# A change to a kernel

A Trainium2 kernel in raw Bass. Each change is traced through the code before it is run; then its result is given, and at the end why.

## The inputs

From the reference program:

~~~python
D_MODEL = 1024
BATCH = 1
SEQ = 2048
DEPTH = 1
DEC_BATCH = 8
DEC_SEQ = 8
PAST_LEN = 4096
PAGE_SIZE = 128
SSM_WIDTH = D_MODEL // 2
SSM_GROUP = 16
N_SSM_GROUPS = SSM_WIDTH // SSM_GROUP
SSM_STATE = 64
ATTN_WIDTH = D_MODEL - SSM_WIDTH
HEAD_DIM = 64
N_HEADS = ATTN_WIDTH // HEAD_DIM
N_KV_HEADS = 2
GQA = N_HEADS // N_KV_HEADS
KV_WIDTH = N_KV_HEADS * HEAD_DIM
IN_WIDTH = SSM_WIDTH + ATTN_WIDTH + 2 * KV_WIDTH
WINDOW = 128
BLOCK = 128
NUM_BUCKETS = 32
MAX_DISTANCE = 128
N_EXPERT_GROUPS = 4
EXPERTS_PER_GROUP = 4
N_EXPERTS = N_EXPERT_GROUPS * EXPERTS_PER_GROUP
TOP_K = 2
D_EXPERT = 256
N_MOD = 6
EPS = 1e-6
NEG_INF = -1e30
kernel_name = "hymba_s5_swa_sink_hmoe_decode_step"
~~~

The reference program's inputs, by name, type and shape:

~~~text
x_prompt: float32 [1, 2048, 1024]
x_sample: float32 [8, 8, 1024]
cache_k: float32 [1, 8, 128, 2, 64]
cache_v: float32 [1, 8, 128, 2, 64]
state_ssm_re: float32 [1, 8, 32, 64]
state_ssm_im: float32 [1, 8, 32, 64]
c_prompt: float32 [1, 1024]
c_sample: float32 [8, 1024]
rel_bias_table: float32 [32, 8]
w_ada: float32 [1, 1024, 6144]
b_ada: float32 [1, 6144]
g_pre_mix: float32 [1, 1024]
g_post_mix: float32 [1, 1024]
g_pre_ffn: float32 [1, 1024]
g_post_ffn: float32 [1, 1024]
w_in: float32 [1, 1024, 1280]
ssm_lam_re: float32 [1, 32, 64]
ssm_lam_im: float32 [1, 32, 64]
ssm_log_dt: float32 [1, 32]
ssm_b_re: float32 [1, 32, 64, 16]
ssm_b_im: float32 [1, 32, 64, 16]
ssm_c_re: float32 [1, 32, 16, 64]
ssm_c_im: float32 [1, 32, 16, 64]
ssm_d: float32 [1, 512]
w_glu: float32 [1, 512, 512]
b_glu: float32 [1, 512]
attn_sinks: float32 [1, 8]
g_ssm_out: float32 [1, 512]
g_attn_out: float32 [1, 512]
w_out: float32 [1, 1024, 1024]
w_group_router: float32 [1, 1024, 4]
b_group_router: float32 [1, 4]
w_expert_router: float32 [1, 1024, 4, 4]
b_expert_router: float32 [1, 4, 4]
w_exp_gate: float32 [1, 16, 1024, 256]
w_exp_up: float32 [1, 16, 1024, 256]
w_exp_down: float32 [1, 16, 256, 1024]
~~~

## The kernel

This version passes the check below. Parts that the changes do not touch are left out, as marked.

~~~python
import math
from contextlib import ExitStack
import numpy as np
import concourse.bass as bass
from concourse import mybir
F32 = mybir.dt.float32
F32R = mybir.dt.float32r
BF16 = mybir.dt.bfloat16
I32 = mybir.dt.int32
U32 = mybir.dt.uint32
ALU = mybir.AluOpType
ACT = mybir.ActivationFunctionType
AX = mybir.AxisListType
P = 128
D = 1024
KD = D // P
# ... lines 17 to 20 left out
NT = NPT + 1
TOK = NT * P
SW = 512
AW = 512
# ... lines 25 to 30 left out
WIN = 128
NBUCKET = 32
NH, NKV, GQ = 8, 2, 4
NE, EPG, NEG_ = 16, 4, 4
DE = 256
# ... lines 36 to 56 left out
    def sb(self, name, shape, dt=F32):
        return self.stack.enter_context(self.nc.sbuf_tensor(f"{self.tag}_{name}", shape, dt))
# ... lines 59 to 74 left out
def three_products(nc, out, hi, lo, w_hi, w_lo, first, final):
    nc.tensor.matmul(out, hi, w_hi, start=first, stop=False)
    nc.tensor.matmul(out, hi, w_lo, start=False, stop=False)
    return nc.tensor.matmul(out, lo, w_hi, start=False, stop=final)
# ... lines 79 to 102 left out
def front(nc, T, top, cT):
    with Stage(nc, top, "fr") as s:
# ... lines 105 to 149 left out
        squared, meaned, rooted, rstd_ready, scaled = (s.sem(n) for n in ("squared", "meaned", "rooted", "rstd", "scaled"))
        hn_ready, t_done, moved_a, moved_v = s.sem("hn_ready"), s.sem("t_done"), s.sem("moved_a"), s.sem("moved_v")
        mm_done, out_a, out_v = s.sem("mm_done"), s.sem("out_a"), s.sem("out_v")
        reduced, sins, step, pstep, e_ready, singles = (s.sem(n) for n in ("reduced", "sins", "step", "pstep", "e_ready", "singles"))
# ... lines 154 to 264 left out
        def _(pool):
# ... lines 266 to 270 left out
            for h in range(2):
                at = 64 + 32 * h
# ... lines 273 to 445 left out
        def _(dve):
# ... lines 447 to 455 left out
            def norm(t):
                par = t % 2
                dve.wait_ge(squared, t + 1)
                vec.tensor_scalar(st[:, par, 1:2], st[:, par, 0:1], 1.0 / D, EPS, ALU.mult, ALU.add).then_inc(meaned, 1)
                dve.wait_ge(rooted, t + 1)
# ... lines 461 to 469 left out
            def move(t):
                for h in range(2):
                    part = slice(4 * h, 4 * h + 4)
                    dve.wait_ge(moved_a, t * 2 + h + 1)
                    vec.tensor_tensor(lo[:, t % 2, part, :], ps_t[:, h, :].rearrange("p (k n) -> p k n", k=4),
                                      hi[:, t % 2, part, :].bitcast(F32), ALU.subtract).then_inc(moved_v, 1)
# ... lines 476 to 621 left out
            def tables(c):
# ... lines 623 to 648 left out
                vec.tensor_tensor(R(b, "COS").rearrange("p g (a b) -> p g a b", a=16), x_, y_, ALU.subtract).then_inc(tab_v, 1)
# ... lines 650 to 691 left out
class AttentionBias:
    def __init__(self, s, banks):
        self.tab, self.wide, self.hot = s.sb("tab", [NBUCKET + 1, NH]), s.sb("wide", [NBUCKET + 1, NH, P]), s.sb("hot", [NBUCKET + 1, BW])
        self.rows, self.banks = s.sb("rows", [P, NH, BW]), banks
        self.loaded, self.masked, self.widened, self.done, self.moved = (s.sem(n) for n in ("tab_loaded", "masked", "widened", "bias_done", "bias_moved"))
    def load(self, sp, T):
        sp.dma_start(self.tab[0:NBUCKET, :], T["rel_bias_table"]).then_inc(self.loaded, 16)
        sp.dma_start(self.hot[:, :], T["onehot"]).then_inc(self.loaded, 16)
# ... lines 700 to 702 left out
    def widen_and_move(self, nc, dve):
        nc.vector.memset(self.tab[NBUCKET:NBUCKET + 1, :], MASKED).then_inc(self.masked, 1)
        dve.wait_ge(self.loaded, 32)
# ... lines 706 to 710 left out
    def spread(self, nc, pe):
        pe.wait_ge(self.widened, 1)
        for h in range(NH):
            if h >= 2:
                pe.wait_ge(self.moved, h - 1)
            nc.tensor.matmul(self.banks[h % 2][:, 0:BW], self.wide[:, h, :], self.hot[:, :], start=True, stop=True).then_inc(self.done, 1)
# ... lines 717 to 721 left out
        sb = held.sb
# ... lines 723 to 744 left out
def s5(nc, T, top, cT, first):
    with Stage(nc, top, "s5") as s:
# ... lines 747 to 753 left out
        A, B = s.sb("A", [P, 2, NCH + DB]), s.sb("B", [P, 2, NCH])
# ... lines 755 to 761 left out
        loaded, tail_in, bias_out = s.sem("loaded"), s.sem("tail_in"), s.sem("bias_out")
# ... lines 763 to 766 left out
        turned, added, g_ready, a_ready, b_ready, h_ready = (s.sem(n) for n in ("turned", "added", "g_ready", "a_ready", "b_ready", "h_ready"))
# ... lines 768 to 785 left out
        def _(sp):
# ... lines 787 to 805 left out
            sp.dma_start(us[:, :, :], usv).then_inc(loaded, 16)
            sp.dma_start(ident[:, :], T["ident"]).then_inc(loaded, 16)
# ... lines 808 to 852 left out
        def _(act):
            C = nc.scalar.activation
            def gather(g):
# ... lines 856 to 860 left out
                C(ug[:, q, 0:2, :].rearrange("p i (j c) -> p i j c", j=L), u[:, :, :, cols(g)], ACT.Copy).then_inc(ug_ready, 1)
                C(ug[0:DB, q, 2, :].rearrange("p (j c) -> p j c", j=L), us[:, :, cols(g)], ACT.Copy).then_inc(ug_ready, 1)
            def before(g):
# ... lines 864 to 866 left out
                C(A[:, g % 2, NCH:], R(g % U5, "H0"), ACT.Copy).then_inc(h_ready, 1)
            def out(g):
# ... lines 869 to 871 left out
                C(yT[:, g % 2, :], ps_v[:, 0:NCH + DB], ACT.Copy).then_inc(yT_ready, 1)
            def spread(g):
                act.wait_ge(y_flipped, g + 1)
                C(y[:, :, :, cols(g)], ps_y[:, 0:2 * P].rearrange("p (i j c) -> p i j c", i=2, j=L), ACT.Copy)
                C(ys[:, :, cols(g)], ps_y[0:DB, 2 * P:3 * P].rearrange("p (j c) -> p j c", j=L), ACT.Copy).then_inc(y_out, 1)
            act.wait_ge(loaded, 2 * 16)
# ... lines 878 to 888 left out
        def _(pe):
            bias.spread(nc, pe)
            pe.wait_ge(loaded, 2 * 16)
# ... lines 892 to 899 left out
            def contribute(g):
# ... lines 901 to 903 left out
                if g >= 2:
                    pe.wait_ge(turned, g * 3 - 3)
# ... lines 906 to 955 left out
        def _(pool):
# ... lines 957 to 963 left out
            for n, a, name in ((0, 0, "g_post_mix"), (1, 0, "g_pre_ffn"), (1, 2, "g_post_ffn")):
                for h in range(2):
                    at = 32 * (a + h)
                    pool.dma_start(gains[at:at + NRW, n, :], T[name][:, h * 512:(h + 1) * 512].partition_broadcast(NRW)).then_inc(consts, 16)
            for g in range(NG):
                par = g % 2
                pool.wait_ge(g_ready, g + 1)
# ... lines 971 to 978 left out
        def _(dve):
# ... lines 980 to 984 left out
            dve.wait_ge(loaded, 2 * 16)
# ... lines 986 to 991 left out
            def scan(g):
# ... lines 993 to 1000 left out
                vec.tensor_tensor(w1[:, par, :], ps_s[:, par, 0:NCH], cos, ALU.mult).then_inc(turned, 1)
                vec.tensor_tensor(w2[:, par, :], ps_w[:, par, 0:NCH], sin, ALU.mult).then_inc(turned, 1)
                vec.tensor_copy(ss[:, :, g:g + 1], ps_s[:, par, NCH:NCH + DB].unsqueeze(2)).then_inc(turned, 1)
                dve.wait_ge(turned, g * 3 + 3)
                vec.tensor_tensor(w1[:, par, :], w1[:, par, :], w2[:, par, :], ALU.add).then_inc(added, 1)
                dve.wait_ge(added, g + 1)
                vec.tensor_tensor_scan(G[:, par, :], r8[:, g:g + 1].broadcast_to([P, NCH]), w1[:, par, :], 0.0, ALU.mult, ALU.add).then_inc(g_ready, 1)
                dve.wait_ge(g_ready, g + 1)
# ... lines 1009 to 1030 left out
            dve.wait_ge(turned, 3 * NG)
# ... lines 1032 to 1037 left out
class MixingWeights:
    def __init__(self, held):
        sb = held.sb
# ... lines 1041 to 1063 left out
    def split(self, nc, pool, T):
# ... lines 1065 to 1068 left out
        for k in range(2 + KD):
# ... lines 1070 to 1072 left out
            nc.gpsimd.tensor_tensor(self.lo[:, k, :], self.raw[:, k % 2, :], self.hi[:, k, :].bitcast(F32), ALU.subtract).then_inc(self.rest, 1)
# ... lines 1074 to 1084 left out
def attention(nc, T, top, mw, first):
# ... lines 1086 to 1088 left out
    with Stage(nc, top, "at") as s:
# ... lines 1090 to 1094 left out
        mx, nm, ds = s.sb("mx", [P, 2, NH]), s.sb("nm", [P, 2, NH]), s.sb("ds", [P, 2, NH])
# ... lines 1096 to 1103 left out
        ps_s, ps_q, ps_t, ps_o = s.ps("ps_s", [P, 4, 512]), s.ps("ps_q", [P, 512]), s.ps("ps_t", [P, 2, 512]), s.ps("ps_o", [P, 512])
# ... lines 1105 to 1161 left out
        def _(act):
            A = nc.scalar.activation
            def queries(p):
# ... lines 1165 to 1171 left out
                else:
                    A(qT[:, ORDER[p] % 2, :, :].rearrange("p g n -> p (g n)"), ps_q[:, :], ACT.Copy, scale=HD ** -0.5).then_inc(q_moved, 1)
            def sums(p):
                if ORDER[p] != "S":
                    act.wait_ge(summed, DONE[p])
                    A(oT[:, :], ps_o[:, :], ACT.Copy).then_inc(o_moved, 1)
            def exps(p, half, kv):
# ... lines 1179 to 1186 left out
                if kv:
                    last.then_inc(exped, 1)
                if half and kv:
                    act.wait_ge(shifted, p + 1)
                    A(es[:, p % 2, :], ds[:, p % 2, :], ACT.Exp).then_inc(es_ready, 1)
            def probs(p, half):
                act.wait_ge(turned, 2 * p + half + 1)
                if ORDER[p] == "S":
                    n = 2 * half
                    A(s_pn[:, n, :], ps_t[0:DT, 0, P:2 * P], ACT.Copy)
                    A(s_pc[:, n, :], ps_t[:, 0, 0:P], ACT.Copy).then_inc(pt_a, 1)
                else:
                    b0, h = blocks_of(ORDER[p])[0], HEADS[half][0]
                    A(pT[:, b0:, h:h + 2, :], ps_t[:, 0, :].rearrange("p (h k n) -> p k h n", h=2, k=2)[:, b0:, :, :], ACT.Copy).then_inc(pt_a, 1)
# ... lines 1201 to 1221 left out
        def _(dve):
# ... lines 1223 to 1230 left out
            def maxima(p, half):
# ... lines 1232 to 1246 left out
                else:
                    k0 = WIN * blocks_of(ORDER[p])[0]
                    for h in HEADS[half]:
                        at = h % 2 * 2 * WIN
# ... lines 1251 to 1257 left out
                if half:
                    n, from_ = (NB, s_sink) if ORDER[p] == "S" else (NH, sink)
                    dve.wait_ge(negated, 2 * p + 2)
                    vec.tensor_tensor(ds[:, p % 2, 0:n], from_[:, :], nm[:, p % 2, 0:n], ALU.add).then_inc(shifted, 1)
            def probs(p, half):
                dve.wait_ge(turned, 2 * p + half + 1)
# ... lines 1264 to 1306 left out
        def _(pe):
# ... lines 1308 to 1336 left out
            def scores(p, half):
# ... lines 1338 to 1348 left out
                else:
                    t = ORDER[p]
                    k0 = WIN * blocks_of(t)[0]
                    for g in range(2):
                        for kv in range(NKV):
                            rows, h = slice(kv * HD, (kv + 1) * HD), kv * GQ + 2 * half + g
                            at = g * 2 * WIN
# ... lines 1356 to 1358 left out
            def turn(p, half):
                pe.wait_ge(exped, 2 * p + half + 1)
# ... lines 1361 to 1369 left out
                else:
                    for n, h in enumerate(HEADS[half]):
                        for k in blocks_of(ORDER[p]):
                            at = (n % 2 * 2 + k) * P
                            last = nc.tensor.transpose(ps_t[:, n // 2, at:at + P], sc[:, p % 2, h, k * WIN:(k + 1) * WIN], ident[:, :])
                last.then_inc(turned, 1)
            def attend(p, half):
# ... lines 1377 to 1389 left out
                else:
# ... lines 1391 to 1398 left out
                    if half:
                        last.then_inc(summed, 1)
# ... lines 1401 to 1429 left out
def mixing(nc, T, top, m, lg):
    with Stage(nc, top, "mx") as s:
        ident = s.sb("ident", [P, P])
        w_rt, b_glu, g_s, g_a, mod = m.w_rt, m.b_glu, m.g_s, m.g_a, m.mod
        y, at, x = s.sb("y", [P, 2, SW]), s.sb("at", [P, 2, AW]), s.sb("x", [P, 2, D])
# ... lines 1435 to 1447 left out
        S = {n: s.sem(n) for n in names}
# ... lines 1449 to 1458 left out
        def run(eng, step, pairs=HALF - 1):
# ... lines 1460 to 1471 left out
        def _(sp):
            def load_ya(u, first=False):
                if not first:
                    sp.wait_ge(S["hc_ready"], u.t - 1)
                if u.last:
                    for h in range(2):
                        rows = slice(h * NS, (h + 1) * NS)
                        sp.dma_start(y[rows, u.par, :], T["y"][SEQ:SEQ + NS, :]).then_inc(u.sem("in"), 16)
                        sp.dma_start(at[rows, u.par, :], T["attn"][SEQ:SEQ + NS, :]).then_inc(u.sem("in"), 16)
                else:
                    sp.dma_start(y[:, u.par, :].unsqueeze(1), yv[:, bass.ds(u.t, 1), :]).then_inc(u.sem("in"), 16)
                    sp.dma_start(at[:, u.par, :].unsqueeze(1), av[:, bass.ds(u.t, 1), :]).then_inc(u.sem("in"), 16)
            def load_x(u):
# ... lines 1485 to 1488 left out
                else:
                    sp.dma_start(x[:, u.par, :].unsqueeze(1), xp[:, bass.ds(u.t, 1), :]).then_inc(u.sem("x"), 16)
            def store(u):
                sp.wait_ge(S["hn_ready"], u.t + 1)
                sp.dma_start(x2v[:, bass.ds(u.t, 1), :], x[:, u.par, :].unsqueeze(1)).then_inc(u.sem("stx"), 16)
                sp.dma_start(hnv[:, bass.ds(u.t, 1), :], hn[:, u.par, :].unsqueeze(1)).then_inc(u.sem("sth"), 16)
            def step(before, tile, after, after2):
# ... lines 1496 to 1514 left out
        def _(pool):
# ... lines 1516 to 1531 left out
            def step(before, tile, after, after2):
# ... lines 1533 to 1540 left out
        def _(act):
# ... lines 1542 to 1547 left out
            def square_attn(u):
                A(j4[:, :], at[:, u.par, :], ACT.Square, accum_out=st[:, u.par, 5:6]).then_inc(S["ss5"], 1)
            def glu(u):
                act.wait_ge(S["glu_used"], u.t + 2)
                A(th2[:, :], gv[:, :], ACT.Tanh, scale=0.5).then_inc(S["th2_ready"], 1)
# ... lines 1553 to 1560 left out
            def move(u, dst, flipped, moved):
                act.wait_ge(S[flipped], u.t + 1)
                A(dst[:, 0:4, :], ps_t[:, 0, :].rearrange("p (k n) -> p k n", k=4), ACT.Copy).then_inc(S[moved], 1)
            def round_z(u):
                act.wait_ge(S["z_flipped"], u.t + 1)
                A(zT[:, :, :], ps_z[:, :].rearrange("p (k n) -> p k n", k=4), ACT.Copy).then_inc(S["z_hi"], 1)
            def round_h(u):
                act.wait_ge(S["h_flipped"], u.t + 1)
                for h in range(2):
                    A(hT[:, 4 * h:4 * h + 4, :], ps_t[:, h, :].rearrange("p (k n) -> p k n", k=4), ACT.Copy).then_inc(S["h_moved_a"], 1)
            def step(before, tile, after, after2):
# ... lines 1572 to 1599 left out
        def _(dve):
# ... lines 1601 to 1608 left out
            def move_z(u):
                dve.wait_ge(S["z_hi"], u.t + 1)
                vec.tensor_tensor(z_lo[:, :, :], ps_z[:, :].rearrange("p (k n) -> p k n", k=4), zT[:, :, :].bitcast(F32), ALU.subtract).then_inc(S["z_moved"], 1)
            def move_h(u):
                for h in range(2):
                    part = slice(4 * h, 4 * h + 4)
                    dve.wait_ge(S["h_moved_a"], u.t * 2 + h + 1)
                    vec.tensor_tensor(h_lo[:, part, :], ps_t[:, h, :].rearrange("p (k n) -> p k n", k=4), hT[:, part, :].bitcast(F32),
                                      ALU.subtract).then_inc(S["h_moved_v"], 1)
# ... lines 1618 to 1622 left out
            def norms(u):
                dve.wait_ge(S["r34"], u.t + 1)
                vec.scalar_tensor_tensor(hc[:, u.par, 0:SW], o4[:, :], st[:, u.par, 6:7], g_s[:, :], ALU.mult, ALU.mult)
                vec.scalar_tensor_tensor(hc[:, u.par, SW:], at[:, u.par, :], st[:, u.par, 7:8], g_a[:, :], ALU.mult, ALU.mult).then_inc(S["hc_ready"], 1)
# ... lines 1627 to 1643 left out
            def logits(u):
                dve.wait_ge(S["routed"], u.t + 1)
                vec.tensor_copy(lg[:, bass.ds(u.t, 1), :], ps_t[:, 1, 0:NR].unsqueeze(1)).then_inc(S["lg_used"], 1)
            def step(before, tile, after, after2):
# ... lines 1648 to 1684 left out
        def _(pe):
# ... lines 1686 to 1707 left out
            def mix(u, c):
# ... lines 1709 to 1711 left out
                at_ = slice(c * 512, (c + 1) * 512)
                for k in range(KD):
                    last = three_products(nc, ps_m[:, u.par, at_], hT[:, k, :], h_lo[:, k, :], m.out_hi[:, k, at_], m.out_lo[:, k, at_],
# ... lines 1715 to 1729 left out
            def step(before, tile, after, after2):
# ... lines 1731 to 1741 left out
                    flip_h(after, before)
            pe.wait_ge(S["consts"], NCONST * 16)
            flip_z(Tile(0, 0), True)
            glu(Tile(0, 0))
            flip_z(Tile(0, 1))
            flip_h(Tile(0, 0), None)
            run(pe, step, HALF - 2)
            flip_n(Tile(0, LAST), False)
            route(Tile(0, LAST))
PAIRS = 2 * (SEQ + NS)
NTILE = (PAIRS + NE * (P - 1)) // P
# ... lines 1753 to 1759 stand in the diff
MAGIC_R = 12582912.0
RC = {}
_at = 0
for _n, _w in (("iota", P), ("tile", 2 * NT), ("order", 4), ("keep", NE * NT), ("q", 1), ("valid", NT), ("dump", 2 * NT), ("tau", NTILE)):
    RC[_n] = (_at, _w)
    _at += _w
RCW = _at
def routing_constants():
    q = np.arange(P)
    parts = {"iota": np.tile(np.arange(P), (P, 1)), "tile": np.tile(np.arange(NT), (P, 2)), "order": np.tile([8, 4, 2, 1], (P, 1)),
             "keep": np.tile((np.arange(NT) > 0).astype(int), (P, NE)), "q": q[:, None], "tau": np.tile(np.arange(NTILE), (P, 1))}
# ... lines 1771 to 1776 left out
def moe(nc, T, top, lg, su, wts):
    E16 = [P, NT, NE]
    with Stage(nc, top, "ex") as s:
        bias, rc = s.sb("bias", [P, NR]), s.sb("rc", [P, RCW])
        before, before_h, ones_h = s.sb("before", [P, P]), s.sb("before_h", [P, P], BF16), s.sb("ones_h", [P, P], BF16)
        f17 = {n: s.sb(n, [P, NT]) for n in ("mg", "gp", "m1", "m2", "e2", "den", "top1")}
        f68 = {n: s.sb(n, [P, NT, 4]) for n in ("ohg", "eq", "ex", "sel", "tmp", "oh1", "oh2")}
        A = s.sb("A", E16, BF16)
        nt, end, begin = s.sb("nt", [P, NE]), s.sb("end", [P, NE]), s.sb("begin", [P, NE])
        sf, sd, st_, sp_ = (s.sb(n, [P, 2 * NT]) for n in ("sf", "sd", "stau", "srow"))
        rowf, rows = s.sb("rowf", [P, NTILE]), s.sb("rows", [P, NTILE], U32)
        ones1, et, plan, et_n = s.sb("ones1", [1, NTILE]), s.sb("et", [1, 3, NTILE]), s.sb("plan", [1, 3, NTILE], I32), s.sb("et_n", [1, NTILE])
        ident, ones16 = s.sb("ident", [P, P]), s.sb("ones16", [P, NE])
        wgu, wd = s.sb("wgu", [P, NSL * KD * 2 * DE]), s.sb("wd", [P, NSL * 2 * D])
        x, xT, x_lo = s.sb("x", [P, U, D]), s.sb("xT", [P, KD, P], F32R), s.sb("x_lo", [P, KD, P], F32R)
# ... lines 1792 to 1797 stand in the diff
        cmp = gates[0:1, :].rearrange("p (t e) -> p t e", e=NE)
        o, free = s.sb("o", [P, 2, D]), s.sb("free", [16, 4])
        o_all, TE = o[:, :, :].rearrange("p n d -> p (n d)"), NT * NE
        OH, prod = (o_all[:, n * 2 * TE:(n + 1) * 2 * TE].rearrange("p (k t e) -> p k t e", k=2, e=NE) for n in range(2))
        sumt, slot = o_all[:, 4 * TE:5 * TE].rearrange("p (e t) -> p e t", t=NT), o_all[:, 5 * TE:6 * TE].rearrange("p (t e) -> p t e", e=NE)
        ps_t, ps_h, ps_a, ps_o = s.ps("ps_t", [P, 2, 512]), s.ps("ps_h", [P, 2, 512]), s.ps("ps_a", [P, 512]), s.ps("ps_o", [P, D])
        x2_kept, G2 = s.sb("x2", [P, NKEPT, D]), o
        x2_hi, x2_lo = (w[:, :, :].rearrange("p a (n d) -> p (a n) d", d=D).bitcast(F32) for w in (w_hi, w_lo))
        x2_of = lambda t: (x2_kept[:, t, :] if t < NKEPT else x2_hi[:, t - NKEPT, :] if t < NKEPT + 8 else x2_lo[:, t - NKEPT - 8, :])
        norm, eps = s.sb("norm", [P, NT, 3]), s.sb("eps", [P, 1])
        r = wgu[:, 0:2 * U * D].rearrange("p (n k d) -> p n k d", n=U, k=2)
# ... lines 1809 to 1815 stand in the diff
        C = {n: rc[:, a:a + w] for n, (a, w) in RC.items()}
        half = lambda n: slice(0, NT) if n == 0 else slice(NT, 2 * NT)
        blk = s.block()
        for n in range(U):
            for name in ("gu", "d", "x", "r", "y"):
                S[name, n] = s.sem(f"{name}{n}")
        HT = NTILE // 2
        LAST = NT - 1
        yv = T["o_y_prompt"].rearrange("a (n p) d -> p (a n) d", p=P)
        rows_of = lambda t: slice(0, NS) if t == LAST else slice(0, P)
        sem = lambda name, par: S[f"{name}_{'odd' if par else 'even'}"]
        gv, uv = (T[n].rearrange("a e (k p) f -> p (a e) k f", p=P) for n in ("w_exp_gate", "w_exp_up"))
        dv = T["w_exp_down"].rearrange("a e (k p) n -> p (a e) k n", p=P)
        gu_slots = wgu[:, :].rearrange("p (s k f) -> p s k f", s=NSL, k=KD)
        d_slots = wd[:, :].rearrange("p (s k f) -> p s k f", s=NSL, k=2)
        @blk.sync
        def _(sp):
            sp.dma_start(rc[:, :], T["rconst"]).then_inc(S["loaded"], 16)
            sp.dma_start(bias[:, 0:NEG_], T["b_group_router"][0, :].partition_broadcast(P)).then_inc(S["loaded"], 16)
            sp.dma_start(bias[:, NEG_:], T["b_expert_router"].rearrange("a g e -> (a g e)").partition_broadcast(P)).then_inc(S["loaded"], 16)
            sp.dma_start(before[:, :], T["before"]).then_inc(S["loaded"], 16)
            sp.dma_start(ident[:, :], T["ident"]).then_inc(S["loaded"], 16)
            sp.dma_start(x2_kept[:, :, :], T["x2"][0:NKEPT * P, :].rearrange("(n p) d -> p n d", p=P)).then_inc(S["x2_in"], 16)
            sp.wait_ge(S["planned"], 1)
            def expert(t):
                e = sp.value_load(plan[0:1, 0, bass.ds(t, 1)], min_val=0, max_val=NE - 1)
                fresh = sp.value_load(plan[0:1, 1, bass.ds(t, 1)], min_val=0, max_val=1)
                return e, fresh, sp.value_load(plan[0:1, 2, bass.ds(t, 1)], min_val=0, max_val=NSL - 1)
            def gate_up_weights(t, n):
                e, fresh, slot = expert(t)
                sp.wait_ge(S["w_split"], t * PARTS + PARTS)
                for half, view in enumerate((gv, uv)):
                    sp.dma_start(gu_slots[:, bass.ds(slot, 1), :, half * DE:(half + 1) * DE], view[:, bass.ds(e, 1), :, :], cond=fresh).then_inc(S["gu", n], 16)
            def down_weights(t, n):
                e, fresh, slot = expert(t)
                sp.wait_ge(S["d_done"], t + 1)
                sp.dma_start(d_slots[:, bass.ds(slot, 1), :, :], dv[:, bass.ds(e, 1), :, :], cond=fresh).then_inc(S["d", n], 16)
            for t in range(AHEAD):
                gate_up_weights(t, t)
            with sp.Fori(0, NTILE // U - 1) as i:
# ... lines 1856 to 1858 left out
            for n in range(U):
                t = NTILE - U + n
                if t + AHEAD < NTILE:
                    gate_up_weights(t + AHEAD, (n + AHEAD) % U)
                down_weights(t, n)
            sp.wait_ge(S["gu_done"], NTILE)
            for t in range(NKEPT, NT):
                sp.dma_start(x2_of(t)[rows_of(t), :], T["x2"][t * P:t * P + rows_of(t).stop, :]).then_inc(S["x2_rest"], 16)
            sp.wait_ge(S["st_even"], (HT + 1) * 16)
            sp.wait_ge(S["st_odd"], (HT + 1) * 16)
            sp.dma_start(G2[:, 0, :], mod_row(T, 5)).then_inc(S["G2_in"], 16)
            for b in range(DB):
                sp.dma_start(G2[b * DT:(b + 1) * DT, 1, :], mod_row(T, 5, 1 + b, DT)).then_inc(S["G2_in"], 16)
            for t in range(NT):
                sp.wait_ge(S["y_ready"], t + 1)
# ... lines 1874 to 1878 left out
        def _(pool):
            pool.dma_start(free[0:16, 0:2], T["rconst"][0:16, 0:2]).then_inc(S["st_even"], 16)
            pool.dma_start(free[0:16, 2:4], T["rconst"][0:16, 2:4]).then_inc(S["st_odd"], 16)
            pool.wait_ge(S["rows_ready"], 1)
            def gather(t):
                pool.indirect_dma_start(x[:, t % U, :], None, T["hn2"], bass.IndirectOffsetOnAxis(rows[:, t:t + 1], 0)).then_inc(S["x", t % U], 16)
# ... lines 1885 to 1888 left out
            def refill(t):
                pool.wait_ge(S["x_flipped"], t + 1)
# ... lines 1891 to 1895 left out
            for t in range(NTILE):
                if t + 2 < NTILE - U:
# ... lines 1898 to 1901 left out
            for t in range(NT):
                if t >= U:
                    pool.wait_ge(S["f_ready"], t - U + 1)
                for k in range(2):
                    pool.indirect_dma_start(r[:, t % U, k, :], None, T["moe"], bass.IndirectOffsetOnAxis(su[:, k, t:t + 1], 0)).then_inc(S["r", t % U], 16)
        @blk.scalar
        def _(act):
            act.sem_inc(S["o_out_a"], 1)
            A = nc.scalar.activation
            act.wait_ge(S["de"], 1)
            A(f68["ex"][:, :, :], f68["ex"][:, :, :], ACT.Exp).then_inc(S["exped"], 1)
            act.wait_ge(S["de"], 2)
            A(f17["e2"][:, :], f17["e2"][:, :], ACT.Exp).then_inc(S["exped"], 1)
            def move_x(t):
                act.wait_ge(S["x_flipped"], t + 1)
                for h in range(2):
                    A(xT[:, 4 * h:4 * h + 4, :], ps_t[:, h, :].rearrange("p (k n) -> p k n", k=4), ACT.Copy).then_inc(S["x_moved_a"], 1)
            def round_w(t, par, parts, slot):
                for c in parts:
                    A(w_hi[:, par, c * PW:(c + 1) * PW], wgu[:, bass.ds(slot * (KD * 2 * DE) + c * PW, PW)], ACT.Copy).then_inc(S["w_rounded"], 1)
            def weights_of(t, n, q):
                act.wait_ge(S["gu", n], q * 32 + 32)
                return act.value_load(plan[0:1, 2, bass.ds(t, 1)], min_val=0, max_val=NSL - 1)
            def gate(t, par):
                act.wait_ge(S["gu_done"], t + 1)
# ... lines 1927 to 1933 stand in the diff
                A(o[:, par, 0:512], ps_o[:, 0:512], ACT.Copy).then_inc(S["o_out_a"], 1)
            act.wait_ge(S["planned"], 1)
            round_w(0, 0, range(PARTS), weights_of(0, 0, 0))
            move_x(0)
            round_w(1, 1, range(PARTS), weights_of(1, 1, 0))
# ... lines 1939 to 1944 stand in the diff
                gate(t, par)
                move_x(t + 1)
                if more:
                    slot = weights_of(t + 2, (k + 2) % U, i + (k + 2) // U)
# ... lines 1949 to 1954 stand in the diff
                for k in range(1, U + 1):
                    step(i * U + k, k, i)
            for k in range(1, U - 1):
                step(NTILE - U + k, k, NTILE // U - 1, k == 1)
# ... lines 1959 to 1964 stand in the diff
                act.wait_ge(S["r", t % U], (t // U + 1) * 32)
                if t >= 3:
                    act.wait_ge(S["f_ready"], t - 2)
                A(f1[R, t % 3, :], r[R, t % U, 0, :], ACT.Copy, scale=wts[R, 0, t:t + 1]).then_inc(S["f1_ready"], 1)
            def root(t):
                R = rows_of(t)
                act.wait_ge(S["f_ready"], t + 1)
                A(junk[R, :], f[R, t % U, :], ACT.Square, accum_out=norm[R, t, 0:1]).then_inc(S["summed"], 1)
                act.wait_ge(S["summed"], t + 1)
                A(norm[R, t, 1:2], norm[R, t, 0:1], ACT.Sqrt, scale=1.0 / D, bias=eps[R, :]).then_inc(S["rooted"], 1)
            act.wait_ge(S["eps_set"], 1)
            first(0)
# ... lines 1977 to 1982 left out
        def _(dve):
            vec = nc.vector
            dve.sem_inc(S["o_out_v"], 1)
            dve.sem_inc(S["w_split"], NSL * PARTS)
            chain = Steps(dve, S["step"])
# ... lines 1988 to 2000 left out
            vec.memset(eps[:, :], EPS).then_inc(S["eps_set"], 1)
# ... lines 2002 to 2004 left out
            dve.wait_ge(S["loaded"], 5 * 16)
# ... lines 2006 to 2008 left out
            vec.tensor_tensor(ex[:, :, :], gl, over4(mg), ALU.subtract).then_inc(S["de"], 1)
            dve.wait_ge(S["de"], 1)
# ... lines 2011 to 2016 left out
            vec.tensor_tensor(e2, m2, m1, ALU.subtract).then_inc(S["de"], 1)
            dve.wait_ge(S["de"], 2)
# ... lines 2019 to 2023 left out
            vec.tensor_tensor(A[:, :, :], OH[:, 0, :, :], OH[:, 1, :, :], ALU.add).then_inc(S["hot"], 1)
            dve.wait_ge(S["exped"], 2)
# ... lines 2026 to 2031 left out
            dve.wait_ge(S["counted"], 1)
# ... lines 2033 to 2039 left out
            tt(cmp[:, :, :], C["tau"][0:1, :].unsqueeze(2).broadcast_to([1, NTILE, NE]), end[0:1, :].unsqueeze(1).broadcast_to([1, NTILE, NE]), ALU.is_ge)
# ... lines 2041 to 2044 left out
            tt(fresh[:, 1:], expert[:, 1:], expert[:, 0:NTILE - 1], ALU.not_equal)
            chain.then(vec.tensor_tensor_scan(et_n[:, :], ones1[:, :], fresh, -1.0, ALU.mult, ALU.add))
            ts(slot_w, et_n[:, :], 1.0 / NSL, 0.5 / NSL - 0.5, ALU.mult, ALU.add)
            ts(slot_w, slot_w, MAGIC_R, None, ALU.add, ALU.bypass)
            ts(slot_w, slot_w, -MAGIC_R, None, ALU.add, ALU.bypass)
            chain.then(vec.scalar_tensor_tensor(slot_w, slot_w, -float(NSL), et_n[:, :], ALU.mult, ALU.add))
            vec.tensor_copy(plan[:, :, :], et[:, :, :]).then_inc(S["planned"], 1)
            dve.wait_ge(S["planned"], 1)
            tt(begin[:, :], end[:, :], nt[:, :], ALU.subtract)
            ts(begin[:, :], begin[:, :], float(P), None, ALU.mult, ALU.bypass)
            tt(sumt[:, :, :], sumt[:, :, :], counts, ALU.subtract)
            tt(sumt[:, :, :], sumt[:, :, :], begin[:, :].unsqueeze(2).broadcast_to([P, NE, NT]), ALU.add)
            tt(slot[:, :, :], sumt[:, :, :].rearrange("p e t -> p t e"), ps_r.rearrange("p (t e) -> p t e", t=NT), ALU.add)
            tt(prod[:, :, :, :], OH[:, :, :, :], slot[:, :, :].unsqueeze(1).broadcast_to([P, 2, NT, NE]), ALU.mult)
# ... lines 2059 to 2064 left out
            for n in range(2):
                h = half(n)
                wide_t, wide_p = [P, NT, NTILE], [P, NT, P]
# ... lines 2068 to 2070 left out
                vec.tensor_tensor(Pm[:, h, :], sp_[:, h].unsqueeze(2).broadcast_to(wide_p), C["iota"].unsqueeze(1).broadcast_to(wide_p), ALU.is_equal).then_inc(S["matched"], 1)
                dve.wait_ge(S["matched"], n + 1)
            chain.mark(vec.tensor_copy(su[:, :, :].rearrange("p k t -> p (k t)"), sf[:, :]))
            dve.wait_ge(S["turned"], 1)
            chain.then(vec.tensor_copy(rowf[:, :], ps_i[:, NTILE:]))
            vec.scalar_tensor_tensor(rows[:, :], rowf[:, :], float(P), ps_i[:, 0:NTILE], ALU.mult, ALU.add).then_inc(S["rows_ready"], 1)
            def move_x(t):
                for h in range(2):
                    part = slice(4 * h, 4 * h + 4)
                    dve.wait_ge(S["x_moved_a"], t * 2 + h + 1)
                    vec.tensor_tensor(x_lo[:, part, :], ps_t[:, h, :].rearrange("p (k n) -> p k n", k=4), xT[:, part, :].bitcast(F32),
                                      ALU.subtract).then_inc(S["x_moved_v"], 1)
            def split_w(t, par, parts, slot):
                for c in parts:
# ... lines 2085 to 2090 stand in the diff
            def gate(t, par):
                dve.wait_ge(S["th_ready"], t + 1)
                vec.scalar_tensor_tensor(sg[:, :], th[:, :], 1.0, ps_h[:, par, 0:DE], ALU.add, ALU.mult).then_inc(S["sg_ready"], 1)
                dve.wait_ge(S["sg_ready"], t + 1)
                vec.tensor_tensor(a[:, :], sg[:, :], ps_h[:, par, DE:], ALU.mult).then_inc(S["a_ready"], 1)
            def out(t, par, q):
                dve.wait_ge(S["d_done"], t + NSL + 1)
                dve.wait_ge(sem("st", par), q * 16 + 16)
                vec.tensor_copy(o[:, par, 512:], ps_o[:, 512:]).then_inc(S["o_out_v"], 1)
            move_x(0)
            split_w(1, 1, range(PARTS), slot_of(1))
# ... lines 2102 to 2107 stand in the diff
                move_x(t + 1)
                if more:
# ... lines 2110 to 2115 stand in the diff
                for k in range(1, U + 1):
                    step(i * U + k, k, i)
            for k in range(1, U - 1):
# ... lines 2119 to 2124 stand in the diff
                dve.wait_ge(S["f1_ready"], t + 1)
                vec.scalar_tensor_tensor(f[R, t % U, :], r[R, t % U, 1, :], wts[R, 1, t:t + 1], f1[R, t % 3, :], ALU.mult, ALU.add).then_inc(S["f_ready"], 1)
            def finish(t):
                R = rows_of(t)
                dve.wait_ge(S["rooted"], t + 1)
                vec.reciprocal(norm[R, t, 2:3], norm[R, t, 1:2]).then_inc(S["rstd"], 1)
                dve.wait_ge(S["rstd"], t + 1)
                vec.scalar_tensor_tensor(g[R, t % 2, :], f[R, t % U, :], norm[R, t, 2:3], G2[R, 1 if t == LAST else 0, :], ALU.mult, ALU.mult).then_inc(S["g_ready"], 1)
                dve.wait_ge(S["g_ready"], t + 1)
                if t >= U:
                    dve.wait_ge(S["y", t % U], t // U * 16)
                if t >= NKEPT:
                    dve.wait_ge(S["x2_rest"], (NT - NKEPT) * 16)
                vec.tensor_tensor(y[R, t % U, :], g[R, t % 2, :], x2_of(t)[R, :], ALU.add).then_inc(S["y_ready"], 1)
            dve.wait_ge(S["x2_in"], 16)
            weigh(0)
            weigh(1)
            dve.wait_ge(S["G2_in"], (1 + DB) * 16)
# ... lines 2143 to 2147 left out
        def _(pe):
            pe.sem_inc(S["d_done"], NSL)
            pe.wait_ge(S["hot"], 1)
            a16 = A[:, :, :].rearrange("p t e -> p (t e)")
            nc.tensor.matmul(ps_r, before_h[:, :], a16, start=True, stop=True)
            nc.tensor.matmul(ps_c, ones_h[:, :], a16, start=True, stop=True).then_inc(S["counted"], 1)
            for n in range(2):
                pe.wait_ge(S["matched"], n + 1)
                for i in range(half(n).start, half(n).stop):
                    last = nc.tensor.matmul(ps_i, Pm[:, i, :], Tq[:, i, :, :].rearrange("p a n -> p (a n)"), start=(i == 0), stop=(i == 2 * NT - 1))
            last.then_inc(S["turned"], 1)
            def flip_x(t, n, q, first=False):
                pe.wait_ge(S["x", n], q * 16 + 16)
                if not first:
                    pe.wait_ge(S["x_moved_v"], t * 2)
                for k in range(KD):
                    last = nc.tensor.transpose(ps_t[:, k // 4, k % 4 * P:(k % 4 + 1) * P], x[:, n, k * P:(k + 1) * P], ident[:, :])
                last.then_inc(S["x_flipped"], 1)
            def gate_up(t, n):
                pe.wait_ge(S["x_moved_v"], t * 2 + 2)
                pe.wait_ge(S["w_split"], (t + NSL + 1) * PARTS)
                for k in range(KD):
                    at = slice(k * 2 * DE, (k + 1) * 2 * DE)
                    last = three_products(nc, ps_h[:, n % 2, :], xT[:, k, :], x_lo[:, k, :], w_hi[:, n % 2, at], w_lo[:, n % 2, at], k == 0, k == KD - 1)
                last.then_inc(S["gu_done"], 1)
            def flip_a(t):
                pe.wait_ge(S["a_ready"], t + 1)
                for k in range(2):
# ... lines 2176 to 2188 stand in the diff
            def steps(t0, i, n):
                slot = {0: slot_of(t0)}
                for k in range(1, n + 1):
                    gate_up(t0 + k, k % U)
                    if k < n or n < U:
                        slot[k] = slot_of(t0 + k)
                    flip_x(t0 + k + 1, (k + 1) % U, i + (k + 1) // U)
                    down(t0 + k - 1, k - 1, i, slot[k - 1])
                    flip_a(t0 + k)
                return slot
            flip_x(0, 0, 0, True)
# ... lines 2200 to 2202 left out
            with pe.Fori(0, NTILE // U - 1) as i:
                steps(i * U, i, U)
            last_i = NTILE // U - 1
            slot = steps(NTILE - U, last_i, U - 2)
            gate_up(NTILE - 1, U - 1)
            slot[U - 1] = slot_of(NTILE - 1)
            down(NTILE - 2, U - 2, last_i, slot[U - 2])
            flip_a(NTILE - 1)
            down(NTILE - 1, U - 1, last_i, slot[U - 1])
# ... lines 2212 to 2221 left out
SCRATCH = {"mods": ((1 + DB, 6, D), F32), "smods": ((P, 2, D), F32), "proj": ((TOK, INW), F32), "rec": ((NG, P, RECW), F32),
           "hpre": ((P, NG * DB), F32), "r8": ((P, NG), F32), "y": ((TOK, SW), F32), "bias_rows": ((P, RB), F32),
           "attn": ((TOK, AW), F32), "attn_s": ((P, 2 * NKV * HD), F32), "x2": ((TOK, D), F32), "hn2": ((TOK, D), F32), "moe": ((NSLOT, D), F32)}
# ... lines 2225 to 2267 left out
~~~

## The check

Each version is built for the chip and then run in the instruction-level simulator with its race detector on. The run must end, and the outputs must be finite and agree with the reference within bounds. A version can fail by a data race, a semaphore race, a deadlock, NaN or inf, wrong values, a read of memory that it has not written, or a refusal by the build. The simulator fills memory that was never written with NaN and refuses most reads of bytes that still belong to an earlier tile.

## Change 1, to the kernel above

~~~diff
--- before.py
+++ after.py
@@ -1753,7 +1753,7 @@
 NSLOT = NTILE * P
 NSL = 3
 U = 4
-NKEPT = 6
+NKEPT = 3
 AHEAD = 2
 PARTS = 4
 PW = KD * 2 * DE // PARTS
@@ -1792,6 +1792,7 @@
         x_bf = x[:, :, :].rearrange("p n d -> p (n d)").bitcast(BF16)
         Pm = x_bf[:, 0:2 * NT * P].rearrange("p (t n) -> p t n", n=P)
         Tq = x_bf[:, 2 * NT * P:2 * NT * (P + 2 * NTILE)].rearrange("p (t a n) -> p t a n", a=2, n=NTILE)
+        wd_hi, wd_lo, a_hi, a_lo = (s.sb(n, [P, k], F32R) for n, k in (("wd_hi", D), ("wd_lo", D), ("a_hi", P), ("a_lo", P)))
         w_hi, w_lo = s.sb("w_hi", [P, 2, KD * 2 * DE], F32R), s.sb("w_lo", [P, 2, KD * 2 * DE], F32R)
         gates, aT = s.sb("gates", [P, 3 * DE]), s.sb("aT", [P, 2, P])
         th, sg, a = (gates[:, n * DE:(n + 1) * DE] for n in range(3))
@@ -1809,7 +1810,7 @@
         f = wgu[:, 2 * U * D:3 * U * D].rearrange("p (n d) -> p n d", n=U)
         f1, g = wd[:, 0:3 * D].rearrange("p (n d) -> p n d", n=3), wd[:, 3 * D:5 * D].rearrange("p (n d) -> p n d", n=2)
         y, junk = x, wd[:, 5 * D:6 * D]
-        names = ("x2_in G2_in eps_set f1_ready f_ready summed rooted rstd g_ready y_ready loaded step de exped hot counted planned matched turned rows_ready x_flipped x_moved_a x_moved_v w_rounded w_split x2_rest gu_done th_ready "
+        names = ("x2_in G2_in eps_set f1_ready f_ready summed rooted rstd g_ready y_ready loaded step de exped hot counted planned matched turned rows_ready x_flipped x_moved_a x_moved_v w_rounded w_split x2_rest d_rounded d_split a_split gu_done th_ready "
                  "sg_ready a_ready a_flipped a_moved d_done o_out_a o_out_v st_even st_odd").split()
         S = {n: s.sem(n) for n in names}
         ps_r, ps_c, ps_i = ps_o[:, 0:NT * NE], ps_o[:, 512:512 + NT * NE], ps_a[:, 0:2 * NTILE]
@@ -1927,7 +1928,13 @@
                 A(th[:, :], ps_h[:, par, 0:DE], ACT.Tanh, scale=0.5).then_inc(S["th_ready"], 1)
             def move_a(t):
                 act.wait_ge(S["a_flipped"], t + 1)
-                A(aT[:, :, :], ps_a[:, 0:2 * P].rearrange("p (k n) -> p k n", k=2), ACT.Copy, scale=0.5).then_inc(S["a_moved"], 1)
+                A(a_hi[:, :], ps_a[:, 0:P], ACT.Copy, scale=0.5).then_inc(S["a_moved"], 1)
+                A(aT[:, 1, :], ps_a[:, P:2 * P], ACT.Copy, scale=0.5).then_inc(S["a_moved"], 1)
+            def round_d(t, n, q, slot):
+                act.wait_ge(S["d", n], q * 16 + 16)
+                A(wd_hi[:, :], wd[:, bass.ds(slot * (2 * D), D)], ACT.Copy).then_inc(S["d_rounded"], 1)
+            def slot_of(t):
+                return act.value_load(plan[0:1, 2, bass.ds(t, 1)], min_val=0, max_val=NSL - 1)
             def out(t, par, q):
                 act.wait_ge(S["d_done"], t + NSL + 1)
                 act.wait_ge(sem("st", par), q * 16 + 16)
@@ -1939,6 +1946,7 @@
             gate(0, 0)
             move_x(1)
             round_w(2, 0, range(PARTS), weights_of(2, 2, 0))
+            round_d(0, 0, 0, slot_of(0))
             move_a(0)
             def step(t, k, i, more=True):
                 par = k % 2
@@ -1949,6 +1957,7 @@
                     round_w(t + 2, par, range(PARTS // 2), slot)
                 out(t - 1, 1 - par, i * (U // 2) + (k - 1) // 2)
                 move_a(t)
+                round_d(t, k % U, i + k // U, slot_of(t))
                 if more:
                     round_w(t + 2, par, range(PARTS // 2, PARTS), slot)
             with act.Fori(0, NTILE // U - 1) as i:
@@ -1959,6 +1968,7 @@
             gate(NTILE - 1, 1)
             out(NTILE - 2, 0, HT - 1)
             move_a(NTILE - 1)
+            round_d(NTILE - 1, U - 1, NTILE // U - 1, slot_of(NTILE - 1))
             out(NTILE - 1, 1, HT - 1)
             def first(t):
                 R = rows_of(t)
@@ -2085,6 +2095,11 @@
                     dve.wait_ge(S["w_rounded"], t * PARTS + c + 1)
                     vec.tensor_tensor(w_lo[:, par, c * PW:(c + 1) * PW], wgu[:, bass.ds(slot * (KD * 2 * DE) + c * PW, PW)],
                                       w_hi[:, par, c * PW:(c + 1) * PW].bitcast(F32), ALU.subtract).then_inc(S["w_split"], 1)
+            def split_d(t):
+                dve.wait_ge(S["a_moved"], t * 2 + 1)
+                vec.scalar_tensor_tensor(a_lo[:, :], ps_a[:, 0:P], 0.5, a_hi[:, :].bitcast(F32), ALU.mult, ALU.subtract).then_inc(S["a_split"], 1)
+                dve.wait_ge(S["d_rounded"], t + 1)
+                vec.tensor_tensor(wd_lo[:, :], wd[:, bass.ds(slot_of(t) * (2 * D), D)], wd_hi[:, :].bitcast(F32), ALU.subtract).then_inc(S["d_split"], 1)
             def slot_of(t):
                 return dve.value_load(plan[0:1, 2, bass.ds(t, 1)], min_val=0, max_val=NSL - 1)
             split_w(0, 0, range(PARTS), slot_of(0))
@@ -2102,6 +2117,7 @@
             gate(0, 0)
             move_x(1)
             split_w(2, 0, range(PARTS), slot_of(2))
+            split_d(0)
             def step(t, k, i, more=True):
                 par = k % 2
                 gate(t, par)
@@ -2110,6 +2126,7 @@
                     slot = slot_of(t + 2)
                     split_w(t + 2, par, range(PARTS // 2), slot)
                 out(t - 1, 1 - par, i * (U // 2) + (k - 1) // 2)
+                split_d(t)
                 if more:
                     split_w(t + 2, par, range(PARTS // 2, PARTS), slot)
             with dve.Fori(0, NTILE // U - 1) as i:
@@ -2119,6 +2136,7 @@
                 step(NTILE - U + k, k, NTILE // U - 1, k == 1)
             gate(NTILE - 1, 1)
             out(NTILE - 2, 0, HT - 1)
+            split_d(NTILE - 1)
             out(NTILE - 1, 1, HT - 1)
             def weigh(t):
                 R = rows_of(t)
@@ -2176,13 +2194,15 @@
                     last = nc.tensor.transpose(ps_a[:, k * P:(k + 1) * P], a[:, k * P:(k + 1) * P], ident[:, :])
                 last.then_inc(S["a_flipped"], 1)
             def down(t, n, q, slot):
-                pe.wait_ge(S["a_moved"], t + 1)
-                pe.wait_ge(S["d", n], q * 16 + 16)
+                pe.wait_ge(S["a_moved"], t * 2 + 2)
+                pe.wait_ge(S["a_split"], t + 1)
+                pe.wait_ge(S["d_split"], t + 1)
                 pe.wait_ge(S["o_out_a"], t + 1)
                 pe.wait_ge(S["o_out_v"], t + 1)
                 for c in range(2):
-                    for k in range(2):
-                        last = nc.tensor.matmul(ps_o[:, c * 512:(c + 1) * 512], aT[:, k, :], wd[:, bass.ds((slot * 2 + k) * D + c * 512, 512)], start=(k == 0), stop=(k == 1))
+                    at = slice(c * 512, (c + 1) * 512)
+                    three_products(nc, ps_o[:, at], a_hi[:, :], a_lo[:, :], wd_hi[:, at], wd_lo[:, at], True, False)
+                    last = nc.tensor.matmul(ps_o[:, at], aT[:, 1, :], wd[:, bass.ds((slot * 2 + 1) * D + c * 512, 512)], start=False, stop=True)
                 last.then_inc(S["d_done"], 1)
             def slot_of(t):
                 return pe.value_load(plan[0:1, 2, bass.ds(t, 1)], min_val=0, max_val=NSL - 1)
~~~

### Trace

1. The diff in order.
 - `NKEPT` 6 to 3: `x2_kept`, `x2_of`, `x2_rest`.
 - New F32R tiles `wd_hi`, `wd_lo` [P, 1024] and `a_hi`, `a_lo` [P, 128].
 - Three semaphores: `d_rounded`, `d_split`, `a_split`.
 - ACT `move_a` becomes two copies out of `ps_a`, each incrementing `a_moved`; new `round_d` and `slot_of`.
 - ACT calls `round_d` in the prelude, in `step`, and at the tail.
 - DVE `split_d`: `a_lo` from `ps_a` and `a_hi`, `wd_lo` from `wd` and `wd_hi`; called at the same three places.
 - PE `down`: waits on `a_moved` 2t+2, `a_split`, `d_split`; the `d` wait goes; three F32R products plus one F32 matmul per half of `ps_o`.

2. Space. `x2_kept` loses 3 × 4096 = 12288 bytes per partition. The new tiles take 4096 + 4096 + 512 + 512 = 9216. The stage shrinks by 3072 bytes, so no overflow arises here.

3. `x2_of` with `NKEPT` = 3 and NT = 17. Tiles 0..2 use `x2_kept`, 3..10 use `x2_hi[0..7]`, 11..16 use `x2_lo[0..5]`. Each of `w_hi` and `w_lo` holds 2 × 4096 = 8 × 1024 words, so the indices fit. The 14 loads bring `x2_rest` to 224, and DVE waits for `(NT - NKEPT) * 16` = 224 when t >= 3. The loads follow `sp.wait_ge(S["gu_done"], NTILE)`, after the last reads of both buffers. Closed.

4. The removed `d` wait on PE. Is `wd[:, (slot*2+1)*D ...]` still ordered after its DMA? ACT now has `act.wait_ge(S["d", n], q * 16 + 16)`, then increments `d_rounded`. DVE waits for `d_rounded` t+1, then increments `d_split`, and PE waits for `d_split` t+1. The chain is complete. Tile 0 waits `d0` at 16; t = 4 is called with k = 4, n = 0, q = i + 1 = 1, so 32; t = 47 is n = 3, q = 11, so 192. All agree with one increment of 16 per tile (NTILE = 48).

5. Can a later `wd` load overwrite a slot still being split? `down_weights(t)` waits `d_done >= t + 1`; the start value is 3, so down(t-3) is complete. down(t-3) waited for `d_split` t-2, which follows both the ACT and the DVE reads of that slot. With three slots a fresh load replaces an expert whose last tile is t-3 or earlier. Closed.

6. Single buffering of `wd_hi`, `wd_lo`, `a_hi`, `a_lo`, `aT`. In `step`, ACT runs `out(t - 1, ...)` with `d_done >= t + 3`, so down(t-1) has ended before `move_a(t)` and `round_d(t)` write. DVE runs the same `out` before `split_d(t)`. For t = 1 the value is 4 (one down done); for t = 47 it is 50 (47 done). The tail has `out(NTILE - 2)` first on both engines. DVE's own read of `wd_hi` precedes `d_split`, hence down. Closed.

7. Deadlock. Prelude ACT: `round_d(0)` needs only the first down load, which SP issues after gate/up loads needing at most early splits; then `move_a(0)`. DVE `split_d(0)` takes `a_moved` >= 1, then `d_rounded` >= 1, both supplied. In a middle step, t = 5, PE down(5) is issued after gate_up(6), whose `w_split` was completed in DVE step 4. `down_weights(5)` follows `gate_up_weights(7)`, needing split 4, done in step 2. No cycle shows.

8. Operands. DVE `scalar_tensor_tensor` has one PSUM input and one SBUF input, within the one-PSUM-input rule. Output `a_lo` = 0.5·ps_a − a_hi, matching the ACT scale of 0.5. `aT[:, 0, :]` is no longer written, and `down` reads only `aT[:, 1, :]`. The first product starts the group with `True`; the F32 matmul ends it with `stop=True`. The values come out as hi·hi + hi·lo + lo·hi for k = 0 plus the whole F32 product for k = 1, which is sound.

9. PE reuse of `ps_a`. flip_a(t) overwrites it after down(t-1), which waited `a_moved` 2t and `a_split` t. Both readers have ended. Closed.

10. The two readers of `ps_a` against each other. ACT writes `A(a_hi[:, :], ps_a[:, 0:P], ...)` with `a_moved` += 1, then `A(aT[:, 1, :], ps_a[:, P:2 * P], ...)` with `a_moved` += 1. DVE has `dve.wait_ge(S["a_moved"], t * 2 + 1)`, then reads `ps_a[:, 0:P]`. `ps_a` is [P, 512] F32: 2048 bytes, exactly one bank. Is DVE held until the second ACT copy ends? For t = 0 it passes at 1, while the second copy brings 2; for t = 5 it passes at 11, the second brings 12; for t = 47, 95 against 96. No other wait lies between.

11. So both engines read one bank over all 128 partitions, unordered. The columns are disjoint (0..127 and 128..255), so the bytes do not clash. The Trainium skill's PSUM page says that ACT and DVE in the same bank and quadrant collide even read against read and at disjoint columns, raising an error and returning wrong data.

12. Do they overlap in time? Both engines leave `out(t-1)` on the same `d_done`, and DVE then waits at `a_moved`, so it starts when copy one ends, just as ACT runs copy two. By contrast `move_x` splits its halves over two banks of `ps_t`, and `move_z` waits for its whole one-bank copy.

13. Weighing. Data flow, buffer reuse, counts and space all close. The open place is `ps_a`: DVE's read and ACT's second copy share a bank with nothing ordering them, from tile 0 on. The forecast is a PSUM bank conflict reported as a race; the remaining doubt is whether the detector counts a read against a read.

Verdict before the run: it fails with a data race (chance of passing: 20 in 100).

### Result

The version failed with a data race.

~~~text
PsumBankConflict: PSUM bank conflict (core 0): DVE READ(ex_ps_a) and the earlier Activation READ(ex_ps_a) both use PSUM bank 4, partitions 0-31, and nothing orders them: the earlier instruction is Activation instruction #798 and engine DVE is only synchronized with Activation instructions through #797.
Prior Instruction I-10949 : ACT Activation out=[dt.float32@ex_aT_set+128:[[256, 128], [1, 128]]] in=[dt.float32@ex_ps_a_set+128:[[512, 128], [1, 128]], 0, 0.5, 0] func=ActivationFunctionType.Copy  update:S[ex_a_moved]++1
Current Instruction I-11825 : DVE TensorScalarPtr wait:S[ex_a_moved]>=1 out=[dt.float32r@ex_a_lo_set:[[128, 128], [1, 128]]] in=[dt.float32@ex_ps_a_set:[[512, 128], [1, 128]], 0.5, dt.float32@ex_a_hi_set:[[128, 128], [1, 128]]] op0=AluOpType.mult reverse0=False op1=AluOpType.subtract reverse1=False apply_transpose=False is_tensor_scalar_addr=False is_scalar_tensor_tensor=True is_tensor_tensor_scan=False negate_second_output=False  update:S[ex_a_split]++1
  Fil
~~~

## Trying a fix

Steps 10 and 11 found it: Activation #798, `I-10949`, is the copy into `aT[:, 1, :]`; DVE `I-11825` is synchronized only through #797 by `S[ex_a_moved]>=1`. Both read bank 4. The repair must make DVE's `split_d` wait cover both copies of the tile, 2t + 2.

~~~diff
--- before.py
+++ after.py
@@ -2097,5 +2097,5 @@
                                       w_hi[:, par, c * PW:(c + 1) * PW].bitcast(F32), ALU.subtract).then_inc(S["w_split"], 1)
             def split_d(t):
-                dve.wait_ge(S["a_moved"], t * 2 + 1)
+                dve.wait_ge(S["a_moved"], t * 2 + 2)
                 vec.scalar_tensor_tensor(a_lo[:, :], ps_a[:, 0:P], 0.5, a_hi[:, :].bitcast(F32), ALU.mult, ALU.subtract).then_inc(S["a_split"], 1)
                 dve.wait_ge(S["d_rounded"], t + 1)
~~~

The wait becomes 2 for tile 0 and 96 for tile 47, so both reads of `ps_a` by ACT have ended before DVE reads it. The second copy needs nothing from `split_d`, hence no new cycle, and down(t) still separates both readers from flip_a(t + 1). The one function serves all call places, and no tile grows. The remaining risk is a later fault in the weight split or the smaller `NKEPT` that the early stop hid. Chance of passing: 90 in 100.

The patched version passed the check.

The run confirms that waiting for `t * 2 + 2` removes the bank conflict, and the check finds no second fault behind it; the patched version was not run on a chip. The patch cures the fault. It gives up only the overlap of DVE's read of `ps_a` with ACT's second copy, which was the fault itself. The split products and `NKEPT = 3` stay, and the printed code shows no other place to mend.

## Why change 1 failed

The rule comes from the Trainium skill's PSUM page: two engines may not use one bank and quadrant at once, reads against reads and disjoint columns included. Before the change one ACT copy emptied `ps_a`, and no printed DVE line of the expert loop read it. On a chip an overlap raises `PSUM_COLLISION` and mostly gives wrong data by that page; overlap is likely, since DVE is released as copy two starts (not run).

The trace in hindsight. Step 10 decided it by asking which of the two copies the wait covers, and step 11 supplied the bank rule; both hold. The message settles the doubt in step 13: the detector does count a read against a read. Step 7 assumed SP's loop order, whose lines are left out; neither run reported a deadlock.

To carry over. When one PSUM evacuation is split into several instructions and a second engine accesses the same bank and quadrant, check that every one of them is ordered before or after that access, even if the second engine needs only the first one's columns. Its wait can cover the last of them, or the later ones can wait for its access.
